# A change to a kernel

A Trainium2 kernel in raw Bass. Each change is traced through the code before it is run; then its result is given, and at the end why.

## The inputs

From the reference program:

~~~python
D_MODEL = 1024
BATCH = 1
SEQ = 256
DEPTH = 1
MEM_LEN = 256
GLA_HEADS = 4
GLA_DK = 64
GLA_DV = 128
GLA_RANK = 16
GLA_TAU = 16.0
GLA_CHUNK = 64
GLA_QK = GLA_HEADS * GLA_DK
GLA_V = GLA_HEADS * GLA_DV
FOX_HEADS = 4
FOX_HD = 128
FOX_W = FOX_HEADS * FOX_HD
FOX_BLOCK = 128
MEM_HEADS = 4
MEM_HD = 128
MEM_W = MEM_HEADS * MEM_HD
N_BRANCH = 3
BRANCH_W = 512
D_FF = -(-8 * D_MODEL // (3 * 256)) * 256
EPS = 1e-6
IN_SIZES = (GLA_QK, GLA_QK, GLA_V, GLA_V, GLA_RANK,
            FOX_W, FOX_W, FOX_W, FOX_HEADS,
            MEM_W,
            N_BRANCH * D_MODEL)
IN_WIDTH = sum(IN_SIZES)
IN_OFFSETS = tuple(int(o) for o in np.cumsum(IN_SIZES)[:-1])
DEPTH_2 = 2
N_MIXERS = 2
NORM_EPS = 1e-6
NEG = -1e30
D_FF_2 = 4 * D_MODEL
RET_HEADS = 4
RET_DK = D_MODEL // RET_HEADS
RET_DV = 2 * RET_DK
RET_CHUNK = 128
RET_THETA = 10000.0
RET_IN = 2 * RET_HEADS * RET_DK + 2 * RET_HEADS * RET_DV
MOBA_HEADS = 8
MOBA_DH = D_MODEL // MOBA_HEADS
MOBA_BLOCK = 256
def setup_inputs(seed=0):
    out = dict(first_inputs(seed))
    for name, value in second_inputs(seed + 1).items():
        if name != "x":
            out[name + "_2"] = value
    return out
def setup_inputs(seed=0):
    import zlib
    import numpy as np
    out = dict(_drawn_inputs(seed))
    spreads = {}
    factors = {'g_gla_out': 35.448,
     'b_fox_f': 26.056,
     'g_fox_q': 104.588,
     'g_fox_k': 107.333,
     'g_mem': 8.0,
     'g_mem_q': 8.0,
     'g_mem_k': 8.0,
     'ln_mlp_post_1_2': 21.488,
     'b_gla_a': 3.072,
     'g_ffn': 8.0,
     'ln_mix_post_0_2': 42.184,
     'ln_mlp_pre_0_2': 37.408,
     'ln_mlp_post_0_2': 40.816,
     'ln_mix_pre_1_2': 3.489,
     'ln_mix_post_1_2': 44.016,
     'ln_mix_pre_0_2': 4.31,
     'ln_mlp_pre_1_2': 8.0}
    for name, (base, spread) in spreads.items():
        noise = np.random.default_rng([zlib.crc32(name.encode()), seed]).standard_normal(out[name].shape)
        drawn = base * np.exp(spread * noise) if base else spread * noise
        out[name] = __import__('jax').numpy.asarray(drawn.astype(out[name].dtype))
    for name, factor in factors.items():
        out[name] = (out[name] * factor).astype(out[name].dtype)
    return out
~~~

## The kernel

This version passes the check below. Parts that the changes do not touch are left out, as marked.

~~~python
from contextlib import ExitStack
import numpy as np
import concourse.bass as bass
from concourse import mybir
F32 = mybir.dt.float32
F32R = mybir.dt.float32r
U32 = mybir.dt.uint32
EXP_AND_LN = 6
ALU = mybir.AluOpType
ACT = mybir.ActivationFunctionType
AX = mybir.AxisListType
P = 128
TOK = 256
D = 1024
DK = D // P
C = 512
# ... lines 17 to 22 left out
HD = 128
RING = 4
GK = 4
# ... lines 26 to 28 left out
def plan():
    G, U, kts = {}, {}, []
# ... lines 31 to 63 left out
    return G, U, kts
G, U, KTS = plan()
NG = len(KTS)
UNITS = list(U)
GEND = {n: (G[UNITS[k + 1]] if k + 1 < len(UNITS) else NG) for k, n in enumerate(UNITS)}
def plan_drain():
    drain, count = {}, {"act": 0, "dve": 0}
    for n in UNITS:
        by = "dve" if n.startswith(("gate", "branch", "wout", "ffd", "reto", "down", "mobao")) else "act"
        drain[n] = (by, count[by])
        count[by] += 2
# ... lines 75 to 83 left out
IN_COLS = {"gqk": 0, "gv": 512, "gg": 1024, "fq": 1552, "fk": 2064, "fv": 2576, "mq": 3092}
GATE_COL = {"gla": 3604, "fox": 3604 + D, "mem": 3604 + 2 * D}
BRANCH_ROW = {"gla": 0, "fox": 1, "mem": 2}
def plan_aux():
    plan, used = {}, [0] * 4
    def use(name, banks, first=0):
        for b, bank in enumerate(banks):
            used[bank] += 1
            plan[(name, first + b)] = (bank, used[bank])
    use("memT", [0, 1, 2, 3])
    use("xT", [0, 1, 2, 3])
    use("small", [0])
    use("rows20", [1])
    use("gaT", [1])
    use("z", [0])
    use("mkT", [2, 3])
    use("foxcum", [1])
    use("cum", [2])
    use("suf", [3])
# ... lines 103 to 150 left out
AUX = plan_aux()
# ... lines 152 to 171 left out
    at = 0
# ... lines 173 to 199 left out
CPACK = pack_constants()
GAIN_COLS = {}
# ... lines 202 to 206 left out
NGAIN = _at
# ... lines 208 to 221 left out
def build(nc, wstream, x_in, mem_in, cpack, gpack, wsmall, w_a2, b_a, b_fox, b_gate, post, rett, mobat, dmask, out):
    ctx = ExitStack()
    with ctx:
        KB = 1024
        BASE = 16640
        def at(name, shape, kb, dt=F32):
            return nc.alloc_sbuf_tensor_at(name, shape, dt, offset=BASE + int(kb * KB))
        raw = at("raw", [P, RING, GK, C], 0)
        Wh = at("Wh", [P, RING, GK, C], 32, F32R)
        Wl = at("Wl", [P, RING, GK, C], 64, F32R)
# ... lines 232 to 234 left out
        cst = at("cst", [P, CPACK.shape[1]], 120)
        gains = at("gains", [P, NGAIN], 124.25)
        sc = at("sc", [P, NSCAL], 124.5)
        grow = at("grow", [P, D], 127)
        R = 131
        memTh = at("memTh", [P, DK, TOK], R, F32R)
        memTl = at("memTl", [P, DK, TOK], R + 8, F32R)
# ... lines 242 to 275 left out
        mrows = at("mrows", [P, 2, D], R + 52)
# ... lines 277 to 281 left out
        RQ = at("RQ", [P, 2, D], R)
        RK = at("RK", [P, 2, D], R + 8)
# ... lines 284 to 287 left out
        RV = at("RV", [P, 4, 2, C], R + 32)
        ryTl = at("ryTl", [P, 16, TOK], R + 32, F32R)
        RG = at("RG", [P, 4, 2, C], R + 48)
        rtab = at("rtab", [P, 2, 2, 256], R + 64)
        rscT = at("rscT", [P, 4, 384], R + 64)
        rdm = at("rdm", [P, 4, 384], R + 70)
        rtmp = at("rtmp", [P, 2, C], 127)
        rge = at("rge", [P, 2, C], 127)
        hTh = at("hTh", [P, MLPK, TOK], R, F32R)
        hTl = at("hTl", [P, MLPK, TOK], R + 32, F32R)
# ... lines 298 to 304 stand in the diff
        BK = at("BK", [P, 2, 2, C], R + 8)
        byTh = at("byTh", [P, 8, TOK], R, F32R)
        byTl = at("byTl", [P, 8, TOK], R + 8, F32R)
        BV = at("BV", [P, 2, 2, C], R + 16)
        bqT = at("bqT", [P, 8, TOK], R + 24)
        bkT = at("bkT", [P, 8, TOK], R + 32)
        bprob = at("bprob", [P, 4, 2, TOK], R + 40)
# ... lines 312 to 315 left out
        ps = [ctx.enter_context(nc.psum_tensor(f"ps{i}", [P, C], F32)) for i in range(4)]
        aux = [ctx.enter_context(nc.psum_tensor(f"aux{i}", [P, C], F32)) for i in range(4)]
        def K(name, a=0, b=None):
            o, w = CONST[name]
            return cst[:, o + a:o + (w if b is None else b)]
        def gcol(name, k=0):
            o, _ = GAIN_COLS[name]
            return gains[:, o + k:o + k + 1]
        def S(name, a=0, b=None):
# ... lines 325 to 328 left out
        def sem(name):
            if name not in sems:
                sems[name] = ctx.enter_context(nc.semaphore(name))
            return sems[name]
        landed = [sem(f"landed{i}") for i in range(RING)]
        hi_ready = sem("hi_ready")
        lo_ready = sem("lo_ready")
        gran_used = sem("gran_used")
        half_done = sem("half_done")
        drained = {"act": sem("drained_act"), "dve": sem("drained_dve")}
        aux_ready = [sem(f"aux_ready{i}") for i in range(4)]
        aux_free = [sem(f"aux_free{i}") for i in range(4)]
        x_rows = x_in.rearrange("(t p) d -> p t d", p=P)
# ... lines 342 to 347 stand in the diff
            else:
                eng.wait_ge(gran_used, GEND[name])
        def wait_drained(eng, name, t):
            eng.wait_ge(drained[DRAIN[name][0]], reads(name, t))
        def ss_count(p, n, t):
            return 2 * t + n + 1 if p == "p4" else 2 * n + t + 1
        def bank(name, t):
            return ps[2 * (U[name] % 2) + t][:, :]
        def wait_aux(eng, name, b=0):
            k, n = AUX[(name, b)]
            eng.wait_ge(aux_ready[k], n)
            return aux[k]
        def wait_read(eng, name, b=0):
            k, n = AUX[(name, b)]
            eng.wait_ge(aux_free[k], n)
        def free(ins, name, b=0):
# ... lines 364 to 380 stand in the diff
                    sp.wait_ge(lo_ready, i * RING + (j + 1 - RING))
                    sp.dma_start(raw[:, j, :, :], by_ring[i, j]).then_inc(landed[j], 16)
            for g in range(NG // RING * RING, NG):
                sp.wait_ge(lo_ready, g + 1 - RING)
                sp.dma_start(raw[:, g % RING, :, :], wstream[g]).then_inc(landed[g % RING], 16)
            for t in range(2):
                for n in range(2):
                    sp.wait_ge(sem("x6_rows"), 2 * t + n + 1)
                    sp.dma_start(out_rows[:, t, n * C:(n + 1) * C], x[:, t, n * C:(n + 1) * C]).then_inc(sem("out_done"), 16)
            sp.wait_ge(sem("out_done"), 64)
        @block.gpsimd
        def _(pool):
# ... lines 393 to 398 left out
            def times_head(rows, key):
                pool.wait_ge(sem("norm_rstd"), NORMS[key])
                v = per_head(rows)
                return nc.gpsimd.tensor_tensor(v, v, S(f"{key}_rstd").unsqueeze(2).broadcast_to([P, 8, HD]), ALU.mult)
            def head_norm(key, unit, rows, before):
# ... lines 404 to 406 left out
                nc.gpsimd.tensor_tensor(sq[:, :, :], rows[:, :, :], rows[:, :, :], ALU.mult).then_inc(sem(f"{key}_sq"), 1)
                power(key, 8)
                times_head(rows, key).then_inc(sem(f"{key}_unit"), 1)
            pool.wait_ge(sem("mem_in1"), 16)
# ... lines 411 to 422 left out
            for e in range(3):
                nc.gpsimd.tensor_tensor(gla_e[:, 1 + e, :, :], gla_e[:, 1 + e, :, :],
                                        GQK[:, :, 0:256] if e == 0 else GQK[:, :, 256:512],
                                        ALU.mult).then_inc(sem("gla_in"), 1)
            pool.wait_ge(sem("gg_rec"), 1)
            wait_drained(pool, "gg", 1)
            nc.gpsimd.tensor_tensor(GG[:, :, :], GG[:, :, :], gexp[:, :, :], ALU.mult).then_inc(sem("gg_silu"), 1)
# ... lines 430 to 432 left out
            nc.gpsimd.tensor_tensor(sq[:, :, :], go[:, :, :], go[:, :, :], ALU.mult).then_inc(sem("go_sq"), 1)
            power("go", 8)
            pool.wait_ge(sem("gg_silu"), 1)
            nc.gpsimd.tensor_tensor(GG[:, :, :], go[:, :, :], GG[:, :, :], ALU.mult).then_inc(sem("go_gated"), 1)
# ... lines 437 to 450 left out
            def swiglu(n, count):
                pool.wait_ge(sem("lsig_ready"), count + 2)
                gup = gu[:, n % 2, :, 0:256]
                nc.gpsimd.tensor_tensor(gup, gup, gu[:, n % 2, :, 256:512], ALU.mult).then_inc(sem("ff_prod"), 1)
                pool.wait_ge(sem("ff_prod"), count + 1)
                pool.wait_ge(sem("ff_rec"), count + 1)
                nc.gpsimd.tensor_tensor(gup, gup, fe[:, n % 2, :, :], ALU.mult).then_inc(sem("ff_h"), 1)
# ... lines 458 to 462 left out
            pool.wait_ge(gran_used, G["ret0"])
            pool.dma_start(rtab[:, :, :, :], rett).then_inc(sem("rtab_in"), 16)
            pool.dma_start(rdm[:, :, :], dmask).then_inc(sem("rdm_in"), 16)
            for h in range(4):
                wait_drained(pool, f"ret{8 + h}", 1)
                pool.wait_ge(sem("rg_rec"), h + 1)
                nc.gpsimd.tensor_tensor(RG[:, h, :, :], RG[:, h, :, :], rge[:, :, :], ALU.mult).then_inc(sem("rg_silu"), 1)
# ... lines 470 to 472 left out
            pool.dma_start(grow[:, :], post[0:1, :].broadcast_to([P, D])).then_inc(sem("post_in"), 16)
            def after_mix(p, xk, nxt):
# ... lines 475 to 478 left out
                if nxt is not None:
                    pool.wait_ge(drained["dve"], nxt[1])
                    pool.dma_start(grow[:, :], post[nxt[0]:nxt[0] + 1, :].broadcast_to([P, D])).then_inc(sem("post_in"), 16)
# ... lines 482 to 498 left out
            def rope(k, unit, rows, key):
# ... lines 500 to 503 left out
                for m, (half, f) in enumerate(((0, cos), (1, sin), (1, cos), (0, sin))):
                    nc.gpsimd.tensor_tensor(btmp[:, m, :, :, :], halves[half], f, ALU.mult).then_inc(sem("rope_part"), 1)
                pool.wait_ge(sem("rope_part"), 4 * k + 4)
                nc.gpsimd.tensor_tensor(halves[0], btmp[:, 0, :, :, :], btmp[:, 1, :, :, :], ALU.subtract).then_inc(sem("rope_half"), 1)
# ... lines 508 to 517 left out
        def _(pe):
            def half_granule(slot, th, tl, kts, pair, t, first, last, ready=None):
                for j, kt in enumerate(kts):
                    if ready:
                        ready(kt)
                    for q, (a, w) in enumerate(((th, Wh), (th, Wl), (tl, Wh))):
                        mm = nc.tensor.matmul(ps[2 * pair + t][:, :], a[:, kt, t * P:(t + 1) * P], w[:, slot, j, :],
# ... lines 525 to 527 left out
            def granule(slot, lo_value, th, tl, kts, pair, first, last, read_out):
                pe.wait_ge(lo_ready, lo_value)
                for t in range(2):
                    if first:
                        read_out(t)
                    mm = half_granule(slot, th, tl, kts, pair, t, first, last)
                    if t == 0 and last:
                        mm.then_inc(half_done, 1)
                mm.then_inc(gran_used, 1)
# ... lines 537 to 551 left out
            def tile_by_tile(steps, before, steps0=None, ready=None):
                assert len(steps) <= RING
                for t in range(2):
                    for k, (name, g, (th, tl)) in enumerate(steps0 if steps0 and t == 0 else steps):
                        if (t, k) in before:
                            before[(t, k)]()
                        if t == 0:
                            pe.wait_ge(lo_ready, g + 1)
                        if g == G[name]:
                            bank_read(name)(t)
                        mm = half_granule(g % RING, th, tl, kts_of(name, g), U[name] % 2, t, g == G[name], g == GEND[name] - 1,
                                          ready if t == 0 and name == steps[0][0] else None)
                        if t == 1:
                            mm.then_inc(gran_used, 1)
                        elif g == GEND[name] - 1:
                            mm.then_inc(half_done, 1)
# ... lines 568 to 570 left out
            def open_aux(name, b=0):
                k, n = AUX[(name, b)]
                if n > 1:
                    pe.wait_ge(aux_free[k], n - 1)
                return aux[k]
            def done(ins, name, b=0):
                ins.then_inc(aux_ready[AUX[(name, b)][0]], 1)
            def turn(name, b, blocks):
                o = open_aux(name, b)
                for at, src in blocks:
                    tr = nc.tensor.transpose(o[0:src.shape[1], at:at + P], src, ident)
                done(tr, name, b)
            def turn_rows(name, rows, b):
                turn(name, b, [(kk * TOK + t * P, rows[:, t, (2 * b + kk) * P:(2 * b + kk + 1) * P])
                               for kk in range(2) for t in range(2)])
            def turn_tile(name, rows, ready, t):
                for b in range(2):
                    ready(t, b)
                    turn(name, 2 * t + b, [(j * P, rows[:, t, (4 * b + j) * P:(4 * b + j + 1) * P]) for j in range(4)])
# ... lines 590 to 592 left out
                return lambda: wait_operand(name, (b,))
            def begin(names, name, rows, ready):
                tile_by_tile(steps_of(names, (xTh, xTl)),
                             {(0, 0): half_ready(name, 0), (0, 1): half_ready(name, 1), (0, 2): next_tile(name, rows, ready, 1),
                              (1, 0): half_ready(name, 2), (1, 1): half_ready(name, 3)})
            def wait_operand(name, banks):
                for b in banks:
# ... lines 600 to 634 stand in the diff
            def narrow():
                pe.wait_ge(sem("cst_in"), 16)
                wait_operand("xT", range(4))
                pe.wait_ge(sem("wsm_lo"), 1)
                o = open_aux("small")
                for k in range(DK):
                    nc.tensor.matmul(o[0:20, :], wsmh[:, k, :], xT[:, :, k, :], start=(k == 0), stop=False, skip_group_check=True)
                    mm = nc.tensor.matmul(o[0:20, 0:TOK], wsml[:, k, :], xTh[:, k, :], start=False, stop=(k == DK - 1),
                                          skip_group_check=True)
                done(mm, "small")
            product("mv", (memTh, memTl), before={0: turn_x, 1: narrow})
            wait_read(pe, "small")
            o = open_aux("rows20")
            for t in range(2):
                at0 = slice(t * P, (t + 1) * P)
                nc.tensor.matmul(o[:, 32 * t:32 * t + 20], narT[:, 0, at0], ident[0:20, 0:20], start=True, stop=False)
                mm = nc.tensor.matmul(o[:, 32 * t:32 * t + 20], narT[:, 1, at0], ident[0:20, 0:20], start=False, stop=True)
            done(mm, "rows20")
            def turn_ga():
                pe.wait_ge(sem("ga_rows"), 2)
                turn("gaT", 0, [(t * P, S("ga", 17 * t, 17 * t + 17)) for t in range(2)])
# ... lines 656 to 659 left out
            for t in range(2):
                mm = nc.tensor.matmul(o[:, t * 256:(t + 1) * 256], gaT[:, t * P:(t + 1) * P], wa2[:, :], start=True, stop=True)
            done(mm, "z")
            def turn_mk_and_sums():
                pe.wait_ge(sem("mk_unit"), 1)
                for b in range(2):
                    turn_rows("mkT", MK, b)
# ... lines 667 to 669 left out
                mm = nc.tensor.matmul(o[:, 4:8], K("ones"), S("lf", 0, 4), start=False, stop=True, skip_group_check=True)
# ... lines 671 to 673 left out
            for name, mat in (("cum", "chunk_upto"), ("suf", "chunk_after")):
                o = open_aux(name)
                for t in range(2):
                    mm = nc.tensor.matmul(o[:, t * 256:(t + 1) * 256], K(mat), gla_e[:, 0, t, :], start=True, stop=True)
                done(mm, name)
            o = open_aux("dec")
            for pr in range(2):
                for t in range(2):
                    mm = nc.tensor.matmul(o[:, 4 * pr + 2 * t:4 * pr + 2 * t + 2], gla_e[:, 0, t, pr * P:(pr + 1) * P],
# ... lines 683 to 696 left out
            for t in range(2):
                for pr in range(2):
                    at0 = (2 * t + pr) * P
                    for odd in range(2):
                        r = 64 * odd
                        mm = nc.tensor.matmul(of[odd][:, at0:at0 + P], gkT[r:r + 64, pr, t * P:(t + 1) * P],
# ... lines 703 to 707 left out
            for b, chunks in enumerate(((0, 2), (1,))):
                o = open_aux("cs", b)
                for c in chunks:
                    t, s0 = c // 2, 64 * (c % 2)
                    for h in range(4):
                        r, pr = 64 * (h % 2), h // 2
                        at0 = (c // 2) * 256 + pr * P
                        mm = nc.tensor.matmul(o[r:r + 64, at0:at0 + P], gla_e[s0:s0 + 64, 3, t, 64 * h:64 * h + 64],
# ... lines 716 to 728 left out
            for c in (1, 2, 3):
                t, half = c // 2, c % 2
                i0 = t * P + 64 * half
                for pr in range(2):
                    at0 = (2 * t + pr) * P
                    for odd in range(2):
                        r = 64 * odd
                        mm = nc.tensor.matmul(of[odd][64 * half:64 * half + 64, at0:at0 + P], gqT[r:r + 64, pr, i0:i0 + 64],
# ... lines 737 to 741 left out
            def scores(name, h, qT, kT, h0=0):
                o = open_aux(name, h + h0)
                for t in range(2):
                    mm = nc.tensor.matmul(o[:, t * TOK:(t + 1) * TOK], qT[:, h + h0, t * P:(t + 1) * P], kT[:, h + h0, :],
# ... lines 746 to 751 left out
            def attend(name, h, v, pT, causal=False):
                o = open_aux(name, h)
                for ks in range(2):
                    q0 = P if causal and ks else 0
                    mm = nc.tensor.matmul(o[:, q0:TOK], v(ks), pT[:, h % 4, ks, q0:TOK], start=(ks == 0), stop=(ks == 1))
# ... lines 757 to 762 left out
            def turn_mem():
                for h in range(4):
                    turn_probs("mpT", h, prob, "m_prob")
# ... lines 766 to 785 left out
            for h in range(4):
# ... lines 787 to 793 left out
                mm = nc.tensor.matmul(o[:, TOK + P:2 * TOK], lf1, K("upto"), start=False, stop=True)
# ... lines 795 to 998 left out
        def _(act):
# ... lines 1000 to 1007 left out
            def sigmoid(rows, count, signal):
                act.wait_ge(sem("lsig_ready"), count)
                nc.scalar.activation(rows, rows, ACT.Exp).then_inc(signal, 1)
            def split(g, i=None):
# ... lines 1012 to 1015 left out
                act.wait_ge(landed[slot], land if i is None else i * 16 + land)
                if g >= RING:
                    act.wait_ge(gran_used, used if i is None else i * RING + used)
                nc.scalar.activation(Wh[:, slot, 0:nk, :], raw[:, slot, 0:nk, :], ACT.Copy).then_inc(hi_ready, 1)
# ... lines 1020 to 1027 left out
            def rows(name, dst, key):
                def go():
                    act.wait_ge(sem("norm_rstd"), NORMS[key])
                    for t in range(2):
                        wait_unit(act, name, t)
                        nc.scalar.activation(dst(t), bank(name, t), ACT.Copy,
                                             scale=S(f"{key}_rstd", t, t + 1)).then_inc(drained["act"], 1)
                return go
            def high(name, b, dst, kts, gain=None):
                o = wait_aux(act, name, b)
                if gain is None:
                    nc.scalar.activation(dst[:, kts[0]:kts[-1] + 1, :], o[:, 0:TOK * len(kts)], ACT.Copy)\
                        .then_inc(sem(f"{name}_hi"), 1)
                    return
                for j, kt in enumerate(kts):
                    nc.scalar.activation(dst[:, kt, :], o[:, j * TOK:(j + 1) * TOK], ACT.Copy,
                                         scale=gcol(gain, kt)).then_inc(sem(f"{name}_hi"), 1)
            def high_tile(name, t, dst, gain=None):
                for b in (2 * t, 2 * t + 1):
                    o = wait_aux(act, name, b)
                    k0 = 4 * (b - 2 * t)
                    if gain is None:
                        nc.scalar.activation(dst[:, k0:k0 + 4, t * P:(t + 1) * P], o[:, :].rearrange("p (k t) -> p k t", t=P),
                                             ACT.Copy).then_inc(sem(f"{name}_hi"), 1)
                        continue
                    for j in range(4):
                        nc.scalar.activation(dst[:, k0 + j, t * P:(t + 1) * P], o[:, j * P:(j + 1) * P], ACT.Copy,
                                             scale=gcol(gain, k0 + j)).then_inc(sem(f"{name}_hi"), 1)
# ... lines 1056 to 1065 left out
                high_tile(name, 1, xTh, gain)
            squared = []
            def square(scratch, src, total, signal, count, scale=1.0):
                if squared:
                    act.wait_ge(*squared.pop())
                nc.scalar.activation(scratch, src, ACT.Square, scale=scale, accum_out=total).then_inc(signal, 1)
                squared.append((signal, count))
# ... lines 1073 to 1095 stand in the diff
            nc.scalar.activation(wsmh[:, :, :], wsm[:, :, :], ACT.Copy).then_inc(sem("wsm_hi"), 1)
            for b in range(4):
                high("xT", b, xTh, (2 * b, 2 * b + 1), "g_mix")
            split(3)
            square_sums("x0", x, junk[:, :])
            unit("mk", rows("mk", lambda t: MK[:, t, :], "mem"))
            def narrow_rows():
                o = wait_aux(act, "small")
                free(nc.scalar.activation(narT[:, :, :], o[0:20, :], ACT.Copy), "small")
            def forget_logs():
                wait_read(act, "rows20")
                link(nc.scalar.activation(S("ffa"), S("ffz"), ACT.Abs))
                link(nc.scalar.activation(S("ffa"), S("ffa"), ACT.Exp, scale=-1.0))
                nc.scalar.activation(S("ffl"), S("ffa"), ACT.Ln, bias=1.0).then_inc(sem("ffl"), 1)
            unit("mv", narrow_rows, rows("mv", lambda t: MV[:, t, :], "mem"))
            forget_logs()
            def ga_turned():
                o = wait_aux(act, "gaT")
                free(nc.scalar.activation(gaT[:, :], o[0:17, 0:TOK], ACT.Copy), "gaT")
# ... lines 1115 to 1117 left out
            link(nc.scalar.activation(gla_e[:, 2, :, :], gla_e[:, 1, :, :], ACT.Exp, scale=-1.0))
            nc.scalar.activation(gla_e[:, 3, :, :], gla_e[:, 2, :, :], ACT.Ln, bias=1.0).then_inc(sem("gla_l"), 1)
            def mk_turned():
                for b in range(2):
                    o = wait_aux(act, "mkT", b)
                    free(nc.scalar.activation(mkT[:, 2 * b:2 * b + 2, :], o[:, :], ACT.Copy, scale=gcol("g_mk")), "mkT", b)
# ... lines 1124 to 1126 left out
            nc.scalar.activation(gla_e[:, 1, :, :], o[:, :], ACT.Exp, scale=tau)
# ... lines 1128 to 1140 left out
            def gg_rows():
                act.wait_ge(sem("norm_rstd"), NORMS["x0"])
                for t in range(2):
                    wait_unit(act, "gg", t)
                    nc.scalar.activation(gexp[:, t, :], bank("gg", t), ACT.Abs, scale=S("x0_rstd", t, t + 1))
                    nc.scalar.activation(GG[:, t, :], bank("gg", t), ACT.Copy,
                                         scale=S("x0_rstd", t, t + 1)).then_inc(drained["act"], 1)
# ... lines 1148 to 1192 left out
            def mem_high():
                for h in range(4):
                    high("moT", h, yT["mem"][0], (h,))
# ... lines 1196 to 1235 left out
            def ff(n, i=None):
                name = f"ffn{n}"
                split(G[name] + RING, i)
                count = n if i is None else i * 2 + n
                if n >= 2 or i is not None:
                    act.wait_ge(sem("ff_h"), count - 1)
                for t in range(2):
# ... lines 1243 to 1247 left out
                    nc.scalar.activation(fe[:, n % 2, t, :], o[:, 0:256], ACT.Abs,
                                         scale=S("x1_rstd", t, t + 1)).then_inc(sem("ff_abs"), 1)
                    nc.scalar.activation(gu[:, n % 2, t, :], o[:, :], ACT.Copy,
                                         scale=S("x1_rstd", t, t + 1)).then_inc(drained["act"], 1)
# ... lines 1252 to 1353 left out
            def mlp(m, xname, p, after, gain):
                act.wait_ge(sem(f"{xname}_rows"), 4)
                square_sums(xname, x, junk[:, :])
                def up(n, i=None):
# ... lines 1358 to 1360 left out
                    for t in range(2):
# ... lines 1362 to 1365 left out
                        nc.scalar.activation(hrow[:, n % 2, t, :], bank(name, t), ACT.Relu,
                                             scale=S(f"{xname}_rstd", t, t + 1)).then_inc(drained["act"], 1)
# ... lines 1368 to 1403 left out
            def bq_turned(j):
                for b in range(2):
                    o = wait_aux(act, f"bqT{j}", b)
                    free(nc.scalar.activation(bqT[:, 4 * j + 2 * b:4 * j + 2 * b + 2, :], o[:, :], ACT.Copy,
                                              scale=float(HD) ** -0.5), f"bqT{j}", b)
# ... lines 1409 to 1447 left out
        def _(dve):
# ... lines 1449 to 1453 left out
            def split(g, i=None):
# ... lines 1455 to 1457 left out
                dve.wait_ge(hi_ready, g + 1 if i is None else i * RING + (g + 1))
                nc.vector.tensor_tensor(Wl[:, slot, 0:nk, :], raw[:, slot, 0:nk, :], Wh[:, slot, 0:nk, :].bitcast(F32),
                                        ALU.subtract).then_inc(lo_ready, 1)
# ... lines 1461 to 1468 left out
            def low(name, b, dst, hi, kts, gain=None):
                k, _ = AUX[(name, b)]
                o = aux[k]
                hb = f32(hi)
                if gain is None:
                    dve.wait_ge(sem(f"{name}_hi"), b + 1)
                    i = nc.vector.tensor_tensor(dst[:, kts[0]:kts[-1] + 1, :], per_kt(o, len(kts)), hb[:, kts[0]:kts[-1] + 1, :],
                                                ALU.subtract)
                else:
                    dve.wait_ge(sem(f"{name}_hi"), kts[-1] + 1)
                    for j, kt in enumerate(kts):
                        i = nc.vector.scalar_tensor_tensor(out=dst[:, kt, :], in0=o[:, j * TOK:(j + 1) * TOK],
                                                           scalar=gcol(gain, kt), in1=hb[:, kt, :],
                                                           op0=ALU.mult, op1=ALU.subtract)
                i.then_inc(aux_free[k], 1)
            def f32(t):
                return t[:, :, :].bitcast(F32)
            def low_tile(name, t, dst, hi, gain=None):
                at_t = slice(t * P, (t + 1) * P)
                for b in (2 * t, 2 * t + 1):
                    k, _ = AUX[(name, b)]
# ... lines 1490 to 1494 left out
                    else:
                        for j in range(4):
                            i = nc.vector.scalar_tensor_tensor(out=dst[:, k0 + j, at_t], in0=aux[k][:, j * P:(j + 1) * P],
                                                               scalar=gcol(gain, k0 + j), in1=f32(hi)[:, k0 + j, at_t],
                                                               op0=ALU.mult, op1=ALU.subtract)
                    i.then_inc(aux_free[k], 1)
# ... lines 1501 to 1511 left out
            def power_in(key, n, width, need):
                dve.wait_ge(sem(f"{key}_ss"), need)
                nc.vector.tensor_scalar(S(f"{key}_var", 0, n), S(f"{key}_ss", 0, n), 1.0 / width, EPS, ALU.mult, ALU.add)\
                    .then_inc(sem("norm_var"), 1)
            def head_sums(key):
                dve.wait_ge(sem(f"{key}_sq"), 1)
                link(nc.vector.tensor_reduce(S(f"{key}_ss"), sq[:, :, :].rearrange("p t (h d) -> p (t h) d", d=HD), AX.X, ALU.add))
                nc.vector.tensor_scalar(S(f"{key}_var"), S(f"{key}_ss"), 1.0 / HD, EPS, ALU.mult, ALU.add)\
                    .then_inc(sem("norm_var"), 1)
            def log_sigmoid(rows, z, count):
                dve.wait_ge(sem("log_ready"), count)
                nc.vector.scalar_tensor_tensor(out=rows, in0=z, scalar=0.0, in1=rows, op0=ALU.min, op1=ALU.subtract)\
                    .then_inc(sem("lsig_ready"), 1)
            def x_stats(k):
                power_in(k, 2, D, 2)
            def turned(name, b, dst, scale=None):
                o = wait_aux(dve, name, b)
                if scale is None:
                    free(nc.vector.tensor_copy(dst, o[:, :]), name, b)
# ... lines 1531 to 1552 stand in the diff
            nc.vector.tensor_tensor(wsml[:, :, :], wsm[:, :, :], f32(wsmh), ALU.subtract).then_inc(sem("wsm_lo"), 1)
            for b in range(4):
                low("xT", b, xTl, xTh, (2 * b, 2 * b + 1), "g_mix")
            split(3)
            nc.vector.tensor_scalar(S("gmq_s"), gcol("g_mq"), float(HD) ** -0.5, None, ALU.mult).then_inc(sem("q_gains"), 1)
            nc.vector.tensor_scalar(S("gfq_s"), gcol("g_fq"), float(HD) ** -0.5, None, ALU.mult).then_inc(sem("q_gains"), 1)
            x_stats("x0")
            unit("mk")
            head_sums("mk")
            def narrow():
# ... lines 1563 to 1566 left out
                for t in range(2):
                    nc.vector.tensor_scalar(S("ga", 17 * t, 17 * t + 16), o[:, 32 * t:32 * t + 16], S("x0_rstd", t, t + 1), None,
                                            ALU.mult).then_inc(sem("ga_rows"), 1)
                for t in range(2):
                    i = nc.vector.scalar_tensor_tensor(out=S("ffz", 4 * t, 4 * t + 4), in0=o[:, 32 * t + 16:32 * t + 20],
                                                       scalar=S("x0_rstd", t, t + 1), in1=S("b_fox"), op0=ALU.mult, op1=ALU.add)
# ... lines 1573 to 1575 left out
                nc.vector.scalar_tensor_tensor(out=S("lf"), in0=S("ffz"), scalar=0.0, in1=S("ffl"), op0=ALU.min,
                                               op1=ALU.subtract).then_inc(sem("lf"), 2)
                dve.wait_ge(sem("lf"), 2)
                nc.vector.tensor_scalar(S("nlf"), S("lf"), -1.0, None, ALU.mult).then_inc(sem("nlf"), 1)
            unit("mv")
# ... lines 1581 to 1628 left out
            def normed(k, h, pr, rec, total, widths):
                link(nc.vector.reciprocal(rec(0, 2), total(0, 2)))
                for t in range(2):
                    v = pr[:, h % 4, t, 0:widths[t]]
                    nc.vector.tensor_scalar(v, v, rec(t, t + 1), None, ALU.mult).then_inc(sem(f"{k}_prob"), 1)
# ... lines 1634 to 1638 left out
            def gate_rows(b, n):
                def go():
                    k = 3 * n + BRANCHES.index(b)
                    dve.wait_ge(sem(f"bias{k % 2}"), 16 * (k // 2 + 1))
                    for t in range(2):
                        wait_unit(dve, f"gate_{b}{n}", t)
                        nc.vector.scalar_tensor_tensor(out=gate[b][:, t, :], in0=bank(f"gate_{b}{n}", t),
                                                       scalar=S("x0_rstd", t, t + 1), in1=grow[:, (k % 2) * C:(k % 2 + 1) * C],
                                                       op0=ALU.mult, op1=ALU.add).then_inc(sem("gate_z"), 1)
# ... lines 1648 to 1650 left out
            def gate_lsig(b, n, t):
                dve.wait_ge(sem("gate_log"), 2 * (3 * n + BRANCHES.index(b)) + t + 1)
                nc.vector.scalar_tensor_tensor(out=gate[b][:, t, :], in0=gate[b][:, t, :], scalar=0.0,
                                               in1=bank(f"gate_{b}{n}", t), op0=ALU.min,
                                               op1=ALU.subtract).then_inc(drained["dve"], 1)
# ... lines 1656 to 1672 left out
            def mem_low():
                for h in range(4):
                    low("moT", h, yT["mem"][1], yT["mem"][0], (h,))
# ... lines 1676 to 1961 left out
def kernel(**inputs):
    import concourse.bacc as _bacc
    from concourse.bass_utils import run_bass_kernel_spmd as _run
    I = {k: np.asarray(v) for k, v in inputs.items()}
# ... lines 1966 to 1996 left out
    gpack = np.concatenate([cols(I[k].reshape(-1)) for k in (
        "g_mix", "g_mem", "g_ffn", "ln_mix_pre_0_2", "ln_mlp_pre_0_2", "ln_mix_pre_1_2", "ln_mlp_pre_1_2",
        "g_gla_out", "g_fox_q", "g_fox_k", "g_mem_q", "g_mem_k")], axis=1)
# ... lines 2000 to 2014 left out
~~~

## The check

Each version is built for the chip and then run in the instruction-level simulator with its race detector on. The run must end, and the outputs must be finite and agree with the reference within bounds. A version can fail by a data race, a semaphore race, a deadlock, NaN or inf, wrong values, a read of memory that it has not written, or a refusal by the build. The simulator fills memory that was never written with NaN and refuses most reads of bytes that still belong to an earlier tile.

## Change 1, to the kernel above

~~~diff
--- before.py
+++ after.py
@@ -298,7 +298,7 @@
         hrow = at("hrow", [P, 2, 2, C], R + 64)
         junk = at("junk", [P, D], R + 72)
         junk2 = at("junk2", [P, D], R + 44)
-        warm = at("warm", [P, C], R + 64, F32R)
+        warm = at("warm", [P, TOK], R + 64, F32R)
         yg = at("yg", [P, 2, D], R + 64)
         ygr = at("ygr", [P, 2, D], R + 48)
         BQ = at("BQ", [P, 2, 2, C], R)
@@ -342,6 +342,10 @@
         out_rows = out.rearrange("(t p) d -> p t d", p=P)
         mem_rows = mem_in.rearrange("(t p) d -> p t d", p=P)
         block = ctx.enter_context(nc.Block())
+        MEM_ORDER = [(0, 0), (0, 1), (0, 2), (0, 3), (1, 0), (1, 1), (1, 2), (1, 3),
+                     (0, 4), (0, 5), (1, 4), (1, 5), (0, 6), (0, 7), (1, 6), (1, 7)]
+        def mem_count(t, kt):
+            return sum(k % 4 != 3 for _, k in MEM_ORDER[:MEM_ORDER.index((t, kt)) + 1])
         def wait_unit(eng, name, t):
             if t == 0:
                 eng.wait_ge(half_done, U[name] + 1)
@@ -364,17 +368,17 @@
             return ins.then_inc(aux_free[AUX[(name, b)][0]], 1)
         @block.sync
         def _(sp):
-            sp.dma_start(gains[:, :], gpack).then_inc(sem("gains_in"), 16)
-            sp.dma_start(cst[:, 0:P], cpack[:, 0:P]).then_inc(sem("ident_in"), 16)
-            sp.dma_start(mrows[:, :, 0:C], mem_rows[:, :, 0:C]).then_inc(sem("mem_in0"), 16)
-            sp.dma_start(raw[:, 0, 0:2, :], wstream[0, :, 0:2, :]).then_inc(sem("first_in"), 16)
-            sp.dma_start(mrows[:, :, C:D], mem_rows[:, :, C:D]).then_inc(sem("mem_in1"), 16)
+            sp.dma_start(mrows[:, 0, :], mem_rows[:, 0, :]).then_inc(sem("mem_in0"), 16)
+            sp.dma_start(raw[:, 0, 0:1, :], wstream[0, :, 0:1, :]).then_inc(sem("first_in0"), 16)
+            sp.dma_start(raw[:, 0, 1:2, :], wstream[0, :, 1:2, :]).then_inc(sem("first_in1"), 16)
             sp.dma_start(raw[:, 0, 2:4, :], wstream[0, :, 2:4, :]).then_inc(landed[0], 16)
-            sp.dma_start(raw[:, 1, :, :], wstream[1]).then_inc(landed[1], 16)
+            sp.dma_start(mrows[:, 1, :], mem_rows[:, 1, :]).then_inc(sem("mem_in1"), 16)
+            sp.dma_start(raw[:, 1, 0:2, :], wstream[1, :, 0:2, :]).then_inc(sem("second_in"), 16)
+            sp.dma_start(raw[:, 1, 2:4, :], wstream[1, :, 2:4, :]).then_inc(landed[1], 16)
             sp.dma_start(raw[:, 2, :, :], wstream[2]).then_inc(landed[2], 16)
             sp.dma_start(x[:, :, :], x_rows).then_inc(sem("x_in"), 16)
+            sp.dma_start(raw[:, 3, :, :], wstream[3]).then_inc(landed[3], 16)
             sp.dma_start(cst[:, P:], cpack[:, P:]).then_inc(sem("cst_in"), 16)
-            sp.dma_start(raw[:, 3, :, :], wstream[3]).then_inc(landed[3], 16)
             by_ring = wstream[0:NG // RING * RING].rearrange("(i j) p k c -> i j p k c", j=RING)
             with sp.Fori(1, NG // RING) as i:
                 for j in range(RING):
@@ -600,35 +604,50 @@
                     wait_read(pe, name, b)
             def keep_warm(count):
                 for _ in range(count):
-                    nc.tensor.matmul(bank("mv", 0), warm[:, 0:P], warm[:, :], start=True, stop=True)
-            def first_unit():
-                for g in range(2):
-                    for half in range(2):
-                        if half == 0:
-                            pe.wait_ge(sem("lo_half"), g + 1)
-                        else:
-                            pe.wait_ge(lo_ready, g + 1)
-                        wait_operand("memT", (2 * g + half,))
-                        for j in (2 * half, 2 * half + 1):
-                            for t in range(2):
-                                for q, (a, w) in enumerate(((memTh, Wh), (memTh, Wl), (memTl, Wh))):
-                                    mm = nc.tensor.matmul(bank("mk", t), a[:, 4 * g + j, t * P:(t + 1) * P], w[:, g, j, :],
-                                                          start=(g == 0 and j == 0 and q == 0), stop=(g == 1 and j == 3 and q == 2))
-                                if g == 1 and j == 3 and t == 0:
-                                    mm.then_inc(half_done, 1)
-                    mm.then_inc(gran_used, 1)
+                    nc.tensor.matmul(bank("mv", 0)[:, 0:TOK], warm[:, 0:P], warm[:, :], start=True, stop=True)
+            def first_block(kt, t):
+                if kt % 4 == 3:
+                    wait_read(pe, "memT", 2 * t + kt // 4)
+                else:
+                    pe.wait_ge(sem("mem_lo"), mem_count(t, kt))
+                for q, (a, w) in enumerate(((memTh, Wh), (memTh, Wl), (memTl, Wh))):
+                    mm = nc.tensor.matmul(bank("mk", t), a[:, kt, t * P:(t + 1) * P], w[:, kt // 4, kt % 4, :],
+                                          start=(kt == 0 and q == 0), stop=(kt == 7 and q == 2))
+                return mm
+            def turn_mem(t, b):
+                pe.wait_ge(sem(f"mem_in{t}"), 16)
+                turn("memT", 2 * t + b, [(j * P, mrows[:, t, (4 * b + j) * P:(4 * b + j + 1) * P]) for j in range(4)])
             pe.wait_ge(sem("warm_rows"), 1)
-            keep_warm(9)
+            keep_warm(14)
             pe.wait_ge(sem("ident_in"), 16)
-            for b in range(4):
-                if b == 2:
-                    keep_warm(6)
-                pe.wait_ge(sem(f"mem_in{b // 2}"), 16)
-                turn_rows("memT", mrows, b)
+            turn_mem(0, 0)
             keep_warm(2)
-            first_unit()
+            turn_mem(0, 1)
+            keep_warm(4)
+            for kt in range(4):
+                if kt < 2:
+                    pe.wait_ge(sem("lo_part"), kt + 1)
+                else:
+                    pe.wait_ge(lo_ready, 1)
+                if kt == 3:
+                    turn_mem(1, 0)
+                first_block(kt, 0)
+            turn_mem(1, 1)
+            for kt in range(4):
+                mm = first_block(kt, 1)
+            mm.then_inc(gran_used, 1)
+            for half in range(2):
+                if half == 0:
+                    pe.wait_ge(sem("lo_part"), 3)
+                else:
+                    pe.wait_ge(lo_ready, 2)
+                for t in range(2):
+                    for kt in (4 + 2 * half, 5 + 2 * half):
+                        mm = first_block(kt, t)
+                    if half == 1 and t == 0:
+                        mm.then_inc(half_done, 1)
+            mm.then_inc(gran_used, 1)
             def turn_x():
-                wait_operand("memT", (2, 3))
                 pe.wait_ge(sem("x_in"), 16)
                 for b in range(4):
                     turn_rows("xT", x, b)
@@ -1073,23 +1092,33 @@
             def square_sums(key, rows_of, scratch):
                 for t in range(2):
                     square(scratch, rows_of[:, t, :], S(f"{key}_ss", t, t + 1), sem(f"{key}_ss"), t + 1)
+            nc.scalar.dma_start(gains[:, :], gpack).then_inc(sem("gains_in"), 16)
+            nc.scalar.dma_start(cst[:, 0:P], cpack[:, 0:P]).then_inc(sem("ident_in"), 16)
             nc.scalar.add_instruction(mybir.InstLoadActFuncSet(name=nc.get_next_instruction_name(), act_func_set_id=EXP_AND_LN,
                                                                engine=mybir.EngineType.Activation))
-            def split_half(g, half):
-                if g == 0 and half == 0:
-                    act.wait_ge(sem("first_in"), 16)
-                else:
-                    act.wait_ge(landed[g], 16)
-                ks = slice(2 * half, 2 * half + 2)
+            def split_part(g, kts):
+                arrived = {(0, 0): sem("first_in0"), (0, 1): sem("first_in1"), (0, 2): landed[0], (1, 0): sem("second_in"), (1, 2): landed[1]}
+                act.wait_ge(arrived[(g, kts[0])], 16)
+                ks = slice(kts[0], kts[-1] + 1)
                 nc.scalar.activation(Wh[:, g, ks, :], raw[:, g, ks, :], ACT.Copy)\
-                    .then_inc(hi_ready if half else sem("hi_half"), 1)
+                    .then_inc(hi_ready if kts[-1] == 3 else sem("hi_part"), 1)
+            def mem_high(blocks):
+                for t, kt in blocks:
+                    o = wait_aux(act, "memT", 2 * t + kt // 4)
+                    nc.scalar.activation(memTh[:, kt, t * P:(t + 1) * P], o[:, (kt % 4) * P:(kt % 4 + 1) * P], ACT.Copy,
+                                         scale=gcol("g_mem", kt)).then_inc(sem("memT_hi"), 1)
             act.wait_ge(sem("gains_in"), 16)
-            for b in range(4):
-                high("memT", b, memTh, (2 * b, 2 * b + 1), "g_mem")
-                if b < 2:
-                    split_half(0, b)
-            split_half(1, 0)
-            split_half(1, 1)
+            mem_high(MEM_ORDER[0:2])
+            split_part(0, (0,))
+            mem_high(MEM_ORDER[2:3])
+            split_part(0, (1,))
+            mem_high(MEM_ORDER[3:4])
+            split_part(0, (2, 3))
+            mem_high(MEM_ORDER[4:8])
+            split_part(1, (0, 1))
+            mem_high(MEM_ORDER[8:12])
+            split_part(1, (2, 3))
+            mem_high(MEM_ORDER[12:16])
             split(2)
             square_sums("mem", mrows, junk[:, :])
             act.wait_ge(sem("small_in"), 64)
@@ -1531,22 +1560,35 @@
                 else:
                     free(nc.vector.tensor_scalar(dst, o[:, :], scale, None, ALU.mult), name, b)
             nc.vector.memset(S("ga"), 1.0).then_inc(sem("ga_ones"), 1)
-            def split_half(g, half):
-                if half == 0:
-                    dve.wait_ge(sem("hi_half"), g + 1)
+            def split_part(g, kts, count):
+                if kts[-1] == 3:
+                    dve.wait_ge(hi_ready, g + 1)
                 else:
-                    dve.wait_ge(hi_ready, g + 1)
-                ks = slice(2 * half, 2 * half + 2)
+                    dve.wait_ge(sem("hi_part"), count)
+                ks = slice(kts[0], kts[-1] + 1)
                 nc.vector.tensor_tensor(Wl[:, g, ks, :], raw[:, g, ks, :], Wh[:, g, ks, :].bitcast(F32), ALU.subtract)\
-                    .then_inc(lo_ready if half else sem("lo_half"), 1)
+                    .then_inc(lo_ready if kts[-1] == 3 else sem("lo_part"), 1)
+            def mem_low(blocks):
+                for t, kt in blocks:
+                    n = MEM_ORDER.index((t, kt)) + 1
+                    k, _ = AUX[("memT", 2 * t + kt // 4)]
+                    dve.wait_ge(sem("memT_hi"), n)
+                    nc.vector.scalar_tensor_tensor(out=memTl[:, kt, t * P:(t + 1) * P], in0=aux[k][:, (kt % 4) * P:(kt % 4 + 1) * P],
+                                                   scalar=gcol("g_mem", kt), in1=f32(memTh)[:, kt, t * P:(t + 1) * P], op0=ALU.mult,
+                                                   op1=ALU.subtract).then_inc(aux_free[k] if kt % 4 == 3 else sem("mem_lo"), 1)
             nc.vector.memset(warm[:, :].bitcast(F32), 1.0).then_inc(sem("warm_rows"), 1)
             dve.wait_ge(sem("gains_in"), 16)
-            for b in range(4):
-                low("memT", b, memTl, memTh, (2 * b, 2 * b + 1), "g_mem")
-                if b < 2:
-                    split_half(0, b)
-            split_half(1, 0)
-            split_half(1, 1)
+            mem_low(MEM_ORDER[0:2])
+            split_part(0, (0,), 1)
+            mem_low(MEM_ORDER[2:3])
+            split_part(0, (1,), 2)
+            mem_low(MEM_ORDER[3:4])
+            split_part(0, (2, 3), None)
+            mem_low(MEM_ORDER[4:8])
+            split_part(1, (0, 1), 3)
+            mem_low(MEM_ORDER[8:12])
+            split_part(1, (2, 3), None)
+            mem_low(MEM_ORDER[12:16])
             split(2)
             power_in("mem", 2, D, 2)
             dve.wait_ge(sem("wsm_hi"), 1)
~~~

### Trace

1. Hunks, in order.
 - `warm` shrinks from [P, 512] to [P, 256] at R+64.
 - `MEM_ORDER` (16 (t, kt) pairs) and `mem_count` are added.
 - The sync queue loads `mrows` by t instead of by column half. It splits granule 0 into kt 0, kt 1 and kt 2-3, and granule 1 into halves. New semaphores are `first_in0`, `first_in1` and `second_in`. The gains and identity loads leave this queue.
 - PE: `first_unit` gives way to `first_block` and `turn_mem(t, b)`, with semaphores `lo_part` and `mem_lo`. `turn_x` loses its wait on memT banks 2 and 3.
 - ACT: issues the gains and identity DMAs. `split_part` and `mem_high` replace the half splits.
 - DVE: `split_part` and `mem_low` mirror these.

2. `warm`. The memset covers `warm[:, :]`, and matmuls use `warm[:, 0:P]` and `warm[:, :]`, 256 columns, into `bank("mv", 0)[:, 0:TOK]`. PE waits on `warm_rows` first. The mk blocks write `bank("mk", t)`, so the units' bank formula, `2 * (U % 2) + t`, keeps the dummies apart from them when mk is unit 0 and mv unit 1. The buffer only shrinks, so no new overlap arises.

3. Loads. `mem_in0` now means t = 0 and `mem_in1` means t = 1. `turn_mem(t, b)` waits `mem_in{t}` and reads `mrows[:, t, ...]`, which matches. ACT later runs `square_sums("mem", mrows, ...)` over both t. Before that it has waited on aux banks 0 to 3, and PE filled those only after both mem semaphores, so the wait reaches ACT through PE. GpSimd's `pool.wait_ge(sem("mem_in1"), 16)` guards lines that are left out.

4. Weight parts. The table `arrived` gives (0,0) `first_in0`, (0,1) `first_in1`, (0,2) `landed[0]`, (1,0) `second_in`, (1,2) `landed[1]`. Each names the DMA that writes just those raw columns, and each count is one DMA's 16. Each `landed` still gets one increment of 16 for its first granule, so the later ring counts stand.

5. hi and lo counts. ACT's order gives `hi_part` 1 (kt 0), 2 (kt 1), `hi_ready` 1, `hi_part` 3 (granule 1 kt 0-1), `hi_ready` 2. DVE waits for `hi_part` 1, 2, `hi_ready` 1, `hi_part` 3, `hi_ready` 2. Its output is `lo_part` 1, 2, `lo_ready` 1, `lo_part` 3, `lo_ready` 2. PE waits for `lo_part` 1, `lo_part` 2, `lo_ready` 1 (kt 2 and 3), `lo_part` 3, `lo_ready` 2. Can the ring refill overwrite raw slot 0 early? Granule 4 waits `lo_ready` at 1. The DVE queue is strict FIFO, as is the ACT queue behind `hi_ready`, so kt 0 and 1 are finished by then.

6. `mem_lo` counts. kt 3 and 7 increment `aux_free` instead. The counts are (0,0..2) 1, 2, 3; (1,0..2) 4, 5, 6; (0,4),(0,5) 7, 8; (1,4),(1,5) 9, 10; (0,6) 11; (1,6) 12. `mem_count` yields the same numbers. For (0,3), (1,3), (0,7), (1,7) PE waits for banks 0, 2, 1, 3, and the DVE adds one to each of exactly those. Every `mem_lo` increment comes from the one DVE stream, so no two engines can satisfy a wait in a different order.

7. Does `aux_free` fire too soon? In each bank the block with kt % 4 == 3 stands last in `MEM_ORDER`. For it the DVE waits `memT_hi` at 4, 8, 14 and 16, so ACT's four reads of that bank are done. The removed `wait_operand("memT", (2, 3))` in `turn_x` is covered twice: (0,7) and (1,7) were waited on, and `open_aux` for xT waits the bank's free count at 1.

8. Deadlock by hand. PE turns banks 0 and 1, then does kt 0 (`lo_part` 1, `mem_lo` 1), kt 1 and kt 2. kt 2 needs `lo_ready` 1. ACT gets there after (0,0) to (0,3), all fed by bank 0, and the kt 2-3 split, which needs only a load. DVE's part of that likewise precedes `mem_low(MEM_ORDER[4:8])`. Then PE does `turn_mem(1, 0)`, which feeds ACT's entries 4 to 7, and `turn_mem(1, 1)` after the kt 3 block, which feeds (1,4) in entries 8 to 11. Entries (0,4) and (0,5) need bank 1, turned early. `split_part(1, (0, 1))` needs only a load and earlier entries. Last trip: `lo_ready` 2, then (0,6), (0,7), (1,6), (1,7), with no wait back on PE. No cycle appears.

9. Accumulation. Each t has its own bank. start is set at kt 0 q 0 and stop at kt 7 q 2. Per t the order is 0-3, then 4-5, then 6-7, so all 24 products are added once. `half_done` is raised after t = 0's kt 7. `gran_used` rises after granule 0 and after granule 1, so 1 and 2 as before.

10. Names. `turn_mem`, `mem_high` and `mem_low` are each defined again later in the same functions, `turn_mem()` without arguments. The new ones are called immediately, before the second `def` rebinds the name, and the later lambdas or tables see the later function. No call gets the wrong one.

11. ACT's DMAs. `nc.scalar.dma_start` is a hardware-queue DMA. ACT and DVE wait `gains_in`, and PE waits `ident_in`. The load of `cst[:, P:]` writes other columns. Operands in `mem_low` are one PSUM input and one SBUF input, plus a `[P, 1]` gain. All start at partition 0, and SBUF receives the result.

12. Do ACT and DVE meet in one PSUM bank? Earlier, `low` waited for `kts[-1] + 1`, so ACT had left that bank. Now DVE starts (0,0) at `memT_hi` 1 while ACT reads (0,1) from the same bank 0, at columns 128 to 255. The Trainium skill's PSUM page states that a ScalarE read and a VectorE read of one bank and quadrant at once raise `PSUM_COLLISION`, disjoint columns included. On silicon this is a real exposure. As a memory race it is two reads of disjoint bytes with no writer: PE fills the bank before `aux_ready` and reuses it after `aux_free`. Whether the detector counts read against read is not shown.

13. Weighing. Counts, orders, flags and names all close. The riskiest access is the DVE's read of `aux[k]` beside ACT's read of the same bank. Its bytes are ordered against every write by `dve.wait_ge(sem("memT_hi"), n)` and the `aux_free[k]` increment. A bank conflict reported there is the only failure left standing, and it would come first. The forecast is that the version passes, with B as the alternative.

Verdict before the run: it passes the check (chance of passing: 69 in 100).

### Result

The version failed with a data race.

~~~text
PsumBankConflict: PSUM bank conflict (core 0): DVE READ(aux0) and the earlier Activation READ(aux0) both use PSUM bank 4, partitions 0-31, and nothing orders them: the earlier instruction is Activation instruction #8 and engine DVE is only synchronized with Activation instructions through #3.
Prior Instruction I-5664 : ACT Activation wait:S[aux_ready0]>=1 out=[dt.float32r@memTh_58_set+768:[[2048, 128], [1, 128]]] in=[dt.float32@aux0_set+384:[[512, 128], [1, 128]], 0, dt.float32@gains_55_set+11:[[64, 128], [1, 1]], 0] func=ActivationFunctionType.Copy  update:S[memT_hi]++1
Current Instruction I-7180 : DVE TensorScalarPtr wait:S[memT_hi]>=1 out=[dt.float32r@memTl_59_set:[[2048, 128], [1, 128]]] in=[dt.float32@aux0_set:[[512, 128], [1, 128]], dt.float32@gains_55_set+8:[[64, 128], [1, 1]], dt.float32@memTh_58_set:[[2048, 128], [1, 128]]] op0=AluOpType.mult reverse0=False op1=AluOpType.subtract reverse1=False apply_transpose=False is_tensor_scalar_addr=False is_scalar_tensor_tensor=True is_tensor_tensor_scan=False negate_second_output=False  update:S[mem_lo]++1
~~~

## Trying a fix

Step 12 found this. The DVE's (0,0) read of `aux0` (PSUM bank 4), waiting `memT_hi` at 1, meets Activation instruction #8 at column 384, block (0,3); the DVE is synchronized only through #3. `mem_low` must wait for the bank's last block: 4, 8, 14 or 16.

~~~diff
--- before.py
+++ after.py
@@ -1571,5 +1571,5 @@
             def mem_low(blocks):
                 for t, kt in blocks:
-                    n = MEM_ORDER.index((t, kt)) + 1
+                    n = MEM_ORDER.index((t, kt // 4 * 4 + 3)) + 1
                     k, _ = AUX[("memT", 2 * t + kt // 4)]
                     dve.wait_ge(sem("memT_hi"), n)
~~~

Every DVE read of a memT bank now follows all four ACT reads of it. The new risk is a cycle: the waits at 14 reach past `split_part(1, (2, 3))` on ACT, but ACT there needs only loads and banks 1 and 3. PE fills bank 3 after `lo_ready` 1 and `aux_free[0]` 1, and both need no memT bank but bank 0. No cycle appears; a fault in later code that the first one hid remains the main risk. Chance of passing: 88 in 100.

The patched version passed the check.

The run confirms that the wait for each bank's last block, at 4, 8, 14 or 16, removes the conflict and causes no deadlock; the patched version was not run on a chip. It cures the fault. It gives up the block-by-block overlap of ACT and DVE inside a bank. The waits for (0, 4), (0, 5), (1, 4) and (1, 5) now also span ACT's `split_part(1, (2, 3))`.

## Why change 1 failed

The rule is on the Trainium skill's PSUM page: two engines may not use one PSUM bank and 32-partition quadrant at the same time, reads against reads included. Before the change, `low` waited for `kts[-1] + 1`, so ACT had left the bank.

A chip would be exposed too: the page measured ScalarE-read with VectorE-read raising `PSUM_COLLISION`, with colliding readers mostly getting wrong data.

The trace in hindsight. Step 12 reached the right place. It quoted the collision rule, including disjoint columns, and called the case a real exposure on silicon. It then called it, as a memory race, "two reads of disjoint bytes with no writer", and left open whether the detector counts it. The rule goes by bank and quadrant, so disjoint bytes settle nothing. The false step is 13: it weighed the risk by ordering against writes and forecast a pass, while the open question was ordering against ACT's later reads.

Step 12 had already set the old wait beside the new one, and that comparison was enough to forecast a failure. It named (0, 1) as the partner; (0, 2) and (0, 3) were unordered as well.

To carry over. When a change makes a consumer's wait finer, from a whole PSUM bank to one block of it, check that every access of the other engine to that bank and quadrant is ordered before or after the consumer's, reads at other columns included.
